# A change to a kernel

A Trainium2 kernel in raw Bass. Each change is traced through the code before it is run; then its result is given, and at the end why.

## The inputs

From the reference program:

~~~python
D_MODEL = 1024
BATCH = 1
SEQ = 512
DEPTH = 2
N_META = 16
BLOCK = 128
A_HEADS = 8
A_HEAD_DIM = 64
IDX_HEADS = 8
IDX_DIM = 64
TOPK_MAX = 256
N_BUCKETS = 32
MAX_DISTANCE = 128
B_HEADS = 4
B_QK_DIM = 128
B_V_DIM = 256
ROPE_BASE = 10000.0
C_HEADS = 16
C_HEAD_DIM = 64
D_FF = 2816
CONV_WIDTH = 3
EPS = 1e-6
A_Q = A_HEADS * A_HEAD_DIM
A_IQ = IDX_HEADS * IDX_DIM
B_QK = B_HEADS * B_QK_DIM
B_V = B_HEADS * B_V_DIM
EVEN_SPLITS = [A_Q, A_Q, A_Q, A_IQ, IDX_DIM, IDX_HEADS, B_QK, B_QK, B_V, B_V]
EVEN_IN = sum(EVEN_SPLITS)
EVEN_OUT = A_Q + B_V
C_W = C_HEADS * C_HEAD_DIM
ODD_IN = 3 * C_W
DEPTH_2 = 1
HEAD_DIM = 64
FOX_HEADS = 4
FOX_W = FOX_HEADS * HEAD_DIM
CONV_W = 256
CONV_K = 3
MLSTM_HEADS = 4
MLSTM_W = MLSTM_HEADS * HEAD_DIM
MLSTM_CHUNK = 64
SWA_Q_HEADS = 8
SWA_KV_HEADS = 2
SWA_W = SWA_Q_HEADS * HEAD_DIM
SWA_KV_W = SWA_KV_HEADS * HEAD_DIM
WINDOW = 128
Q_BLOCK = 128
REL_BUCKETS = 32
REL_MAX_DIST = 128
N_BRANCH = 4
IN_COLS = sum(SPLIT_SIZES)
def setup_inputs(seed=0):
    out = dict(first_inputs(seed))
    for name, value in second_inputs(seed + 1).items():
        if name != "x":
            out[name + "_2"] = value
    return out
def setup_inputs(seed=0):
    import zlib
    import numpy as np
    out = dict(_drawn_inputs(seed))
    spreads = {}
    factors = {'ffn_conv_b': 5.952,
     'fox_q_gain_2': 6.751,
     'fox_k_gain_2': 8.0,
     'mlstm_i_bias_2': 200.0,
     'mlstm_h_gain_2': 3.963,
     'swa_q_gain_2': 8.0,
     'swa_k_gain_2': 8.0,
     'swa_sinks_2': 171.665,
     'rel_bias_2': 2.968}
    for name, (base, spread) in spreads.items():
        noise = np.random.default_rng([zlib.crc32(name.encode()), seed]).standard_normal(out[name].shape)
        drawn = base * np.exp(spread * noise) if base else spread * noise
        out[name] = __import__('jax').numpy.asarray(drawn.astype(out[name].dtype))
    for name, factor in factors.items():
        out[name] = (out[name] * factor).astype(out[name].dtype)
    return out
~~~

## The kernel

This version passes the check below. Parts that the changes do not touch are left out, as marked.

~~~python
from contextlib import ExitStack, contextmanager
import numpy as np
import concourse.bass as bass
from concourse import mybir
F32 = mybir.dt.float32
F32R = mybir.dt.float32r
ALU = mybir.AluOpType
ACT = mybir.ActivationFunctionType
AX_X = mybir.AxisListType.X
P = 128
D = 1024
KB = D // P
# ... lines 13 to 45 left out
        self.sem, self.made, self.read = sem, Count(), {}
# ... lines 47 to 55 left out
class Stage:
    def __init__(self, name, first, units, trips=1):
        self.name, self.first, self.units, self.trips = name, first, units, trips
        self.advance = units // 4 if trips > 1 else 0
        assert trips == 1 or units % 4 == 0
        self.end = first + units * trips
def make_plan():
# ... lines 63 to 69 left out
    add("b_v0", 4), add("b_q0", 2), add("b_k0", 2), add("b_g0", 4)
    add("b_q1", 2), add("b_k1", 2), add("b_v1", 4)
# ... lines 72 to 89 left out
PLAN = make_plan()
# ... lines 91 to 119 left out
def program(nc, xT, w_all, params, consts, extra, sinks, relb1, relb2, scratch, out):
    ctx = ExitStack()
    with ctx:
# ... lines 123 to 128 left out
        ps = ctx.enter_context(nc.psum_tensor("ps", [P, 8, 512], F32))
# ... lines 130 to 193 left out
        sig = {n: signal(n) for n in (
# ... lines 195 to 197 left out
            "idx_dup_read", "p_scores", "p_lo", "p_logits", "p_exp", "p_scaled", "p_turned", "p_copied", "p_av",
# ... lines 199 to 219 left out
        def unit(stage, b, i=0):
            u = stage.first + b
# ... lines 222 to 230 left out
        def pe_first(pe, units, T, before=None, both=False):
            js, ns = unit(*units[3])
            xh, xl = normed(T)
            for group in [(k, units[:3]) for k in range(KB)] + [(k, units[3:]) for k in range(KB)]:
# ... lines 235 to 237 left out
                for stage, b in group[1]:
                    j, n = unit(stage, b)
                    if k == 0:
# ... lines 241 to 243 left out
                        elif stage.first + b >= 4:
# ... lines 245 to 251 left out
                if k == 1 and len(group[1]) == 3 and before is not None:
                    tables_product(pe, dsa_views()["tables"])
                if k == NORM_AT and len(group[1]) == 3:
                    if before is not None:
                        before.take(pe, "pe")
# ... lines 257 to 260 left out
        def three_products(pe, bank, j, k, x, blk, first, last, T=T1):
            for part, (w, x_) in enumerate(((wh, x[0]), (wh, x[1]), (wl, x[0]))):
                for h, (c0, c1) in enumerate(halves(T)):
                    mm = pe.matmul(ps[:, bank + h, 0:c1 - c0], w[:, j, k, :], moving(x_, blk, c0, c1),
                                   start=(first and part == 0), stop=(last and part == 2))
            return mm
        def woven_group(pe, u, k, bank, before, x=None, last=KB - 1, T=T1):
            j, n = u % 4, u // 4 + 1
            if k == 0:
                pe.wait_ge(split_ready[j], n)
                pe.wait_ge(acc_free[before % 4], before // 4 + 1)
            mm = three_products(pe, bank, j, k, x if x else normed(T), k, k == 0, k == last, T)
            if k == last:
                mm.then_inc(unit_done[j], 1)
        def woven_evac(v, u, bank, dst, scale=1.0):
# ... lines 276 to 286 left out
        def pe_units(pe, stage, T, src=None, blocks=tuple(range(KB)), groups=None, only=None, start=0, ready=None):
            sh, sl = src if src else normed(T)
            def body(i):
                for b in (range(stage.units) if only is None else only):
                    j, n = unit(stage, b, i)
                    pe.wait_ge(split_ready[j], n)
                    if stage.first + b >= 4:
# ... lines 294 to 340 left out
        def evac_act(act, stage, T, dst, func, only=None):
# ... lines 342 to 358 left out
        def norm_views(T, both=False):
# ... lines 360 to 376 left out
        def norm_act(act, stage, T, off, gain, first, then=None, both=False):
# ... lines 378 to 401 left out
            j, _ = unit(*first)
# ... lines 403 to 414 left out
        def norm_dve(v, stage, T, off, gain, first, both=False):
# ... lines 416 to 436 left out
            j, _ = unit(*first)
# ... lines 438 to 537 left out
        def ffn_pe(pe, l):
            T, TU = FFN_T[l]
            pe_first(pe, [(PLAN[f"ffn{l}_up0"], b) for b in range(4)], T)
            for c, (m0, n) in enumerate(CHUNKS):
                pe_units(pe, PLAN[f"ffn{l}_up{c}"], T, start=(c == 0))
                before = y_ready.reader("pe").value()
                pe_units(pe, PLAN[f"ffn{l}_down{c}"], TU, (YBLK[TU](Yh), YBLK[TU](Yl)), tuple(range(n)), ready=before)
                y_ready.take(pe, "pe", n)
        def turn_pe(pe, jobs, between=None, base=6, first=0):
            for n, (parts, _) in enumerate(jobs, first):
# ... lines 548 to 576 left out
        def turn_copy(eng, who, jobs, scale=1.0, between=None, base=6, first=0, centred=None):
            c = turn_count.setdefault(who, [0, 0])
            for n, (_, copies) in enumerate(jobs, first):
# ... lines 580 to 583 left out
                if centred is not None and who == "act":
                    eng.wait_ge(turn_done[q].sem, c[q])
                    turn_out[q].by(centred_copy(eng, centred, jobs[n - first], q, base))
# ... lines 587 to 643 left out
        S_BANK, F_BANK, T_BANK, O_AT, M_AT_BANK = 0, 4, 2, 6, 7
# ... lines 645 to 655 left out
        def pairs_pe(pe, cases, p, done=0, fill=None):
            N = len(cases)
            for n in range(N + 2):
                if fill:
                    fill(n, 0)
                if n < N:
                    c = cases[n]
                    if n:
                        pe.wait_ge(sig["p_logits"].sem, done + n)
# ... lines 665 to 689 left out
        def pairs_act(act, cases, p, done=0, fill=None):
            N = len(cases)
            for n in range(N + 2):
                if fill:
                    fill(n, 0)
                if n < N:
                    c, a = cases[n], n % 2
                    R, K = c["R"], c["K"]
                    act.wait_ge(sig["p_logits"].sem, done + n + 1)
# ... lines 699 to 717 left out
        def pairs_dve(v, cases, p, done=0, fill=None, between=None):
            N = len(cases)
            for n in range(N + 2):
                if fill:
                    fill(n, 0)
                if n < N:
# ... lines 724 to 734 left out
                    if c["sink"] is None:
                        sig["p_logits"].by(v.tensor_scalar(p["nm"][0:R, a], p["mx"][0:R, a], -1.0, None, ALU.mult))
                    else:
# ... lines 738 to 741 left out
                        sig["p_logits"].by(v.tensor_tensor(p["es"][:, a], c["sink"], p["nm"][:, a], ALU.add))
# ... lines 743 to 769 left out
            hank = Cut(at)(2048)
            at = cut.at
            V = cut(5 * 512, t=5)
            w = Cut(at)
            onehot, vec = [w(384, rows=33) for _ in range(2)], [w(384, rows=8) for _ in range(2)]
            relu = Cut(at)(4 * 512, a=2, h=2)
            A = cut(1344)
            at = cut.at
            tail = Cut(YW + KB * T1, Yf)
            p = pairs_views(cut, tail, 640)
            w = Cut(at)
            vT, iwT = w(4 * T1, b=4), w(T1)[64:72]
            cap = tail(P)
            split = Cut(cut.at, arena_r)
            TBh, TBl, ident_r = split(2048), split(2048), split(P)
            cut = Cut(split.at)
            iwt, m8, rel = cut(32, t=4), cut(8), [cut(8, rows=33) for _ in range(2)]
            PTm = cut(2 * P, h=2)
            masks = [None]
            for i in range(1, 5):
                a = sum(P * x + META for x in range(1, i))
                masks.append(A[:, a:a + P * i + META])
            heads = lambda t: t.rearrange("p (h c) -> p h c", h=8)
            return dict(q=YBLK[T1](Yf[:, 0:YW])[:, 4:8], k=YBLK[T1](Yf[:, YW:2 * YW])[:, 4:8], iq=iq, ikk=ikk, rq=rq,
                        rk=rk, rvT=rvT, V=V, relu=relu, masks=masks, p=p, vT=vT, iwT=iwT, cap=cap, TBh=heads(TBh),
                        TBl=heads(TBl), TBhl=(TBh, TBl), ident_r=ident_r, iwt=iwt, m8=m8, PTm=PTm,
                        tables=dict(rel=rel, onehot=onehot, vec=vec, hank=hank))
        def head(a, h, c0, c1):
            return a[64 * (h % 2):64 * (h % 2) + 64, h // 2, c0:c1]
        QTILE = [(0, META)] + [(META + P * i, META + P * i + P) for i in range(4)]
        def dsa_cases(d):
            cases = []
            for i, (q0, q1) in enumerate(QTILE):
                R, K = q1 - q0, P * i + META
                for b in range(4):
                    scores, src, tiles = [], [], []
                    for part in range(4):
                        for hh in range(2):
                            h = 2 * b + hh
                            bank = S_BANK + hh if i < 4 or hh == 0 else F_BANK
                            sc = both(bank) if i == 4 else ps[:, bank, :]
                            ql = head(d["q"], h, q0, q1)
                            one = d["ident_r"][0:R, 0:R]
                            if part == 0:
                                src.append(sc[0:R, 0:K])
                            if part == 0 and i:
                                scores.append((sc[0:R, 0:P * i], ql, head(d["k"], h, META, META + P * i), True))
                            if part == 1:
                                scores.append((sc[0:R, P * i:K], ql, head(d["k"], h, 0, META), i in (0, 4)))
                            for TB in (d["TBh"], d["TBl"]):
                                if part == 2 and i:
                                    w = min(2, i) * P
                                    scores.append((sc[0:R, P * i - w:P * i], one, TB[:, h, 2 * P - w:2 * P], False))
                                if part == 3 and i < 2:
                                    a = (P, P - META)[i]
                                    scores.append((sc[0:R, P * i:K], one, TB[0:R, h, a:a + META], False))
                    for s in range(i):
                        tiles.append((P * s, P, [ps[:, T_BANK + hh, P * s:P * s + R] for hh in range(2)],
                                      [d["p"]["PT"][:, hh, P * s:P * s + R] for hh in range(2)],
                                      [d["V"][:, s + 1, P * b + 64 * hh:P * b + 64 * hh + 64] for hh in range(2)]))
                    rows = P if i else META
                    meta = [ps[0:rows, M_AT_BANK, P * hh:P * hh + R] for hh in range(2)]
                    tiles.append((P * i, rows, meta, [d["PTm"][0:rows, hh, 0:R] for hh in range(2)],
                                  [d["V"][0:rows, 0, P * b + 64 * hh:P * b + 64 * hh + 64] for hh in range(2)]))
                    turned = ps[0:rows, M_AT_BANK, 0:2 * P].rearrange("p (h c) -> p h c", h=2)
                    copies = [(d["PTm"][0:rows, :, 0:R], turned[:, :, 0:R])]
                    if i:
                        copies.insert(0, (d["p"]["PT"][:, :, 0:P * i], ps[:, T_BANK:T_BANK + 2, 0:P * i]))
                    add = causal[0:META, 384:384 + META] if i == 0 else d["masks"][i]
                    cases.append(dict(R=R, K=K, scores=scores, src=src, add=[add, add], tiles=tiles, copies=copies,
                                      yh=YBLK[T1](Yh)[:, b, q0:q1], yl=YBLK[T1](Yl)[:, b, q0:q1], sink=None))
            return cases
        def dsa_turns(d):
            iw = [(d["iwT"][:, QTILE[i][0]:QTILE[i][1]], 8 * (i - 1), 64) for i in range(1, 5)]
            return [(iw, [(P, (0, 32), d["iwt"])])]
        def dsa_v_jobs(d):
            return [([(d["vT"][:, b, q0:q1], P * b) for b in range(4)], [(q1 - q0, (0, 512), d["V"][0:q1 - q0, i])])
                    for i, (q0, q1) in enumerate(QTILE)]
        AFILL = PLAN["a_v"].first
        BFILL = PLAN["b_v0"].first
# ... lines 850 to 855 stand in the diff
            d = dsa_views()
            pe_first(pe, [(PLAN["a_iq"], b) for b in range(4)], T1, before=sig["v_copied"])
            pe_units(pe, PLAN["a_small"], T1)
            for tick in range(TICKS):
                u = AFILL + tick // KB
                if tick == 10:
                    wait_evacuated(pe, PLAN["a_small"])
                    turn_pe(pe, dsa_turns(d), base=0)
                    for h, (c0, c1) in enumerate(halves(T1)):
                        mm = pe.matmul(ps[64:128, 2 + h, 0:264], ident[0:64, 0:64], d["ikk"][0:64, c0:c1], start=True,
                                       stop=True)
                    sig["idx_dup"].by(mm)
                if tick in INDEX:
                    m = INDEX[tick]
                    i, b = m // 4 + 1, m % 4
                    if m == 0:
                        turned_all(pe, "pe")
                        sig["idx_dup_read"].take(pe, "pe")
                    if m >= 2:
                        pe.wait_ge(sig["idx_relu"].sem, m - 1)
                    for hh in range(2):
                        mm = pe.matmul(ps[:, 2 * (m % 2) + hh, 0:P * i], head(d["iq"], 2 * b + hh, *QTILE[i]),
                                       d["ikk"][64 * hh:64 * hh + 64, META:META + P * i], start=True, stop=True)
                    sig["idx"].by(mm)
                if tick in VTURN:
                    if VTURN[tick] == 0:
                        pe.wait_ge(sig["idx_relu"].sem, 16)
                    turn_pe(pe, [dsa_v_jobs(d)[VTURN[tick]]], base=0, first=VTURN[tick])
                woven_group(pe, u, tick % KB, a_bank(u), u - 2 if u >= AFILL + 2 else u - 3)
            turned_all(pe, "pe")
            sig["tb_lo"].take(pe, "pe")
            def fill(n, part):
                if part:
                    return
                if n < 16:
                    u = BFILL + n // 2
                    for k in range(4 * (n % 2), 4 * (n % 2) + 4):
                        woven_group(pe, u, k, F_BANK, u - 1 if n >= 2 else u - 2)
                if n == 0:
# ... lines 895 to 900 stand in the diff
            split_after(act, PLAN["a_iq"], range(4))
            a = EXTRA["cap"][0]
            act.dma_start(d["cap"], extra[:, a:a + P]).then_inc(tables_landed.sem, 16)
            split_after(act, PLAN["a_small"], range(1))
            for tick in range(TICKS):
                if tick == 4:
                    tables_copy(act, d["tables"]["hank"], d["TBhl"][0])
                    act.preload_act_table_set("natural_log_exp_and_others")
                    act.wait_ge(cst_landed, 16)
                    act.activation(d["ident_r"], ident, ACT.Copy)
                if tick == 10:
                    turn_copy(act, "act", dsa_turns(d), 8 ** -0.5 * 64 ** -0.5, base=0)
                if tick in INDEX:
                    m = INDEX[tick]
                    i = m // 4 + 1
                    act.wait_ge(sig["idx"].sem, m + 1)
                    if m >= 2:
                        act.wait_ge(sig["idx_added"].sem, 2 * (m - 1))
                    sig["idx_relu"].by(act.activation(d["relu"][:, m % 2, :, 0:P * i],
                                                      ps[:, 2 * (m % 2):2 * (m % 2) + 2, 0:P * i], ACT.Relu))
                if tick in VTURN:
                    act.wait_ge(sig["idx_added"].sem, 32)
                    turn_copy(act, "act", [dsa_v_jobs(d)[VTURN[tick]]], base=0, first=VTURN[tick])
                if tick % KB == KB - 1:
                    woven_split(act, AFILL + tick // KB)
            pairs_act(act, dsa_cases(d), d["p"], 0, lambda n, part: n % 2 and n < 16 and not part and woven_split(act, BFILL + n // 2))
        def dsa_dve(v):
            d = dsa_views()
            evac_units(v, PLAN["a_iq"], T1, d["iq"])
            j, n = unit(PLAN["a_small"], 0)
            v.wait_ge(unit_done[j], n)
            r, w = cols(rs_view(T1), T1), ps[:, 2 * j:2 * j + 2, 0:264]
            v.tensor_tensor(cols(d["ikk"][0:64], T1), w[0:64], r[0:64], ALU.mult)
            v.tensor_tensor(cols(d["iwT"], T1), w[64:72], r[64:72], ALU.mult).then_inc(acc_free[j], 1)
            ROUNDS = (KEEP - META) // 8
            def top_k(i, r0, r1):
                rest = d["masks"][i][:, 0:P * i]
                if r0 == 0:
                    diag = rest[:, P * (i - 1):P * i]
                    dve.by(v.tensor_tensor(diag, diag, d["cap"], ALU.min))
                    dve.last(v)
                for _ in range(r0, r1):
                    dve.by(v.max(d["m8"], rest))
                    dve.last(v)
                    dve.by(v.match_replace(rest, d["m8"], rest, TAKEN))
                    dve.last(v)
                if r1 == ROUNDS:
                    dve.by(v.tensor_scalar(rest, rest, TAKEN_LIMIT, NEG, ALU.is_gt, ALU.mult))
                    dve.by(v.memset(d["masks"][i][:, P * i:P * i + META], 0.0))
                    dve.last(v)
                    if i == 1:
                        dve.by(v.tensor_tensor(rest, rest, causal[:, 384:512], ALU.add))
                        dve.last(v)
            dst = [(d["vT"], 1.0), (d["q"], 64 ** -0.5), (d["k"], 1.0)]
            for tick in range(TICKS):
                if tick == 4:
                    tables_split(v, d["tables"]["hank"], *d["TBhl"])
                    v.wait_ge(tables_landed.sem, 16)
                if tick == 10:
                    turn_copy(v, "dve", dsa_turns(d), base=0)
                    sig["idx_dup"].take(v, "dve")
                    sig["idx_dup_read"].by(v.tensor_copy(cols(d["ikk"][64:128], T1), ps[64:128, 2:4, 0:264]))
                    turned_all(v, "dve")
                if tick in INDEX:
                    m = INDEX[tick]
                    i, b = m // 4 + 1, m % 4
                    A = d["masks"][i][:, 0:P * i]
                    if m == 15:
                        v.memset(d["V"][:, 0], 0.0)
                        v.memset(d["p"]["L"][:, 1, 1, 192:640], 0.0)
                    v.wait_ge(sig["idx_relu"].sem, m + 1)
                    for hh in range(2):
                        r, w = d["relu"][:, m % 2, hh, 0:P * i], d["iwt"][:, i - 1, 2 * b + hh:2 * b + hh + 1]
                        if b == 0 and hh == 0:
                            ins = v.tensor_scalar(A, r, w, None, ALU.mult)
                        else:
                            ins = v.scalar_tensor_tensor(out=A, in0=r, scalar=w, in1=A, op0=ALU.mult, op1=ALU.add)
                        sig["idx_added"].by(ins)
                        sig["idx_added"].last(v)
                    if 4 <= m < 8:
                        top_k(1, (0, 4, 8, 11)[m - 4], (4, 8, 11, 14)[m - 4])
                    elif m >= 8:
                        top_k(2, (0, 2, 4, 6, 8, 10, 12, 13)[m - 8], (2, 4, 6, 8, 10, 12, 13, 14)[m - 8])
                if tick in VTURN:
                    turn_copy(v, "dve", [dsa_v_jobs(d)[VTURN[tick]]], base=0, first=VTURN[tick])
                if tick % KB == KB - 1:
                    b = tick // KB
                    woven_evac(v, AFILL + b, a_bank(AFILL + b), dst[b // 4][0][:, b % 4, :], dst[b // 4][1])
                if tick >= 74 and tick % 2 == 0:
                    r = (tick - 74) // 2
                    top_k(3, r, r + 1 if tick < 94 else ROUNDS)
            turned_all(v, "dve")
            made = [(d["rvT"], b) for b in range(4)] + [(d["rq"], 0), (d["rq"], 1), (d["rk"], 0), (d["rk"], 1)]
            def fill(n, part):
                if n % 2 and n < 16 and part == 0:
                    a, b = made[n // 2]
                    woven_evac(v, BFILL + n // 2, F_BANK, a[:, b, :])
            pairs_dve(v, dsa_cases(d), d["p"], 0, fill, lambda n: n < 7 and top_k(4, 2 * n, 2 * n + 2))
        class Fill:
            def __init__(self, do, groups):
                self.do, self.left = do, iter(groups)
            def __call__(self, n):
                for _ in range(n):
                    self.do(*next(self.left))
        def ret_views():
            cut = Cut()
            q, k = cut(2 * T1, b=2), cut(2 * T1, b=2)
            vT1 = Cut(0)(4 * T1, b=4)
            AT = cut(2 * TRI, b=2)
            vT0 = Cut(5 * T1)(4 * T1, b=4)
            V, G = cut(5 * 512, t=5), cut(4 * T1, b=4)
            cos, sin, decay, rt = cut(T1), cut(T1), cut(2 * T1, b=2), cut(T1)
            q1, k1 = cut(2 * T1, b=2), cut(2 * T1, b=2)
            sq, t, sums, rot = cut(2 * T1, b=2), cut(2 * T1, b=2), cut(4, q=2), cut(P)
            sd = Cut(YW + KB * T1, Yf)(T1)
            return dict(qk=((q, k), (q1, k1)), vT=(vT0, vT1), AT=AT, V=V, G=G, cos=cos, sin=sin, decay=decay, rt=rt,
                        sq=sq, t=t, sums=sums, rot=rot, sd=sd)
# ... lines 1018 to 1024 stand in the diff
            else:
                names = [("a_out", 8, 4), ("b_g1", 4, KB)]
            return [(PLAN[n].first + b, k, ks) for n, units, ks in names for b in range(units) for k in range(ks)]
        def ret_block(g, i):
            return 4 * (1 - g) + i
        def ret_fill_pe(pe, u, k, ks):
            before = PLAN["b_g0"].first + 2 if u == PLAN["b_q1"].first else u - 1
            if ks == KB:
                woven_group(pe, u, k, R_FILL, before)
            else:
                woven_group(pe, u, k, R_FILL, before, (YBLK[T1](Yh), YBLK[T1](Yl)), ks - 1)
        def ret_fill_act(act, u, k, ks):
            if k == ks - 1:
                woven_split(act, u)
        def ret_fill_dve(v, u, k, ks):
            if k < ks - 1:
                return
            d = ret_views()
            q1, k1 = d["qk"][1]
            for name, dst in (("b_q1", q1), ("b_k1", k1), ("b_v1", d["vT"][1]), ("b_g1", d["G"])):
                b = u - PLAN[name].first
                if 0 <= b < PLAN[name].units:
                    woven_evac(v, u, R_FILL, dst[:, b, :])
            b = u - PLAN["a_out"].first
            if 0 <= b < PLAN["a_out"].units:
                v.wait_ge(unit_done[u % 4], u // 4 + 1)
                x = cols(X[:, b, :], T1)
                v.tensor_tensor(x, ps[:, R_FILL:R_FILL + 2, 0:264], x, ALU.add).then_inc(acc_free[u % 4], 1)
        def rot_pe(pe, d, g, n, bank):
            x = d["qk"][g][n // 2][:, n % 2, :]
            for h, (c0, c1) in enumerate(halves(T1)):
                mm = pe.matmul(ps[:, bank + h, 0:c1 - c0], d["rot"], x[:, c0:c1], start=True, stop=True)
            sig["rot_made"].by(mm)
        def rot_dve(v, d, g, n, bank):
            x = d["qk"][g][n // 2][:, n % 2, :]
            dve.by(v.tensor_tensor(d["rt"], x, d["cos"], ALU.mult))
            dve.last(v)
            v.wait_ge(sig["rot_made"].sem, 4 * g + n + 1)
            dve.by(v.tensor_tensor(cols(x, T1), ps[:, bank:bank + 2, 0:264], cols(d["sin"], T1), ALU.mult))
            dve.last(v)
            sig["rot_done"].by(v.tensor_tensor(x, d["rt"], x, ALU.add))
            sig["rot_done"].last(v)
        def ret_score(pe, d, g, n):
            hh, s, c0, c1 = RET_PIECES[n]
            q, k = d["qk"][g]
            R = KEYTILE[s][1]
            if n >= 2:
                pe.wait_ge(sig["ret_a"].sem, 12 * g + n - 1)
            sig["ret_s"].by(pe.matmul(ps[0:R, n % 2, 0:c1 - c0], k[:, hh, P * s:P * s + R], q[:, hh, c0:c1],
                                      start=True, stop=True))
        def ret_av(pe, d, g, i):
            hh, b = i // 2, i % 2
            bank = R_OUT + 2 * b
            if b == 0:
                pe.wait_ge(sig["ret_a"].sem, 12 * g + 6 * hh + 6)
            if 4 * g + i >= 2:
                pe.wait_ge(sig["ret_t"].sem, 4 * g + i - 1)
            for s in range(5):
                for h, (h0, h1) in enumerate(halves(T1)):
                    c0 = max(P * s, h0)
                    if c0 < h1:
                        a, R = TILE_AT[s] + c0 - P * s, KEYTILE[s][1]
                        mm = pe.matmul(ps[:, bank + h, c0 - h0:264], d["V"][0:R, s, 256 * hh + P * b:256 * hh + P * b + P],
                                       d["AT"][0:R, hh, a:a + h1 - c0], start=(s == 0), stop=(s == (2, 4)[h]),
                                       skip_group_check=True)
            sig["ret_o"].by(mm)
        def ret_var(pe, d, g, hh):
            pe.wait_ge(sig["ret_sum"].sem, 2 * g + hh + 1)
            if hh == 0:
                pe.wait_ge(sig["ret_a"].sem, 12 * g + 12)
            else:
                pe.wait_ge(sig["ret_std"].sem, 2 * g + 1)
            for h, (c0, c1) in enumerate(halves(T1)):
                mm = pe.matmul(ps[:, h, 0:264], ones, d["sq"][:, 0, c0:c1], start=True, stop=True)
            sig["ret_var"].by(mm)
# ... lines 1100 to 1110 stand in the diff
                if n >= 2:
                    pe.wait_ge(sig["rot_done"].sem, n - 1)
                rot_pe(pe, d, 0, n, ROT_BANK[n])
        def ret_pe(pe, g, fill):
            d = ret_views()
            if g == 0:
                pe.wait_ge(sig["rot_done"].sem, 3)
            else:
                pe.wait_ge(sig["rot_done"].sem, 8)
                pe.wait_ge(sig["ret_std"].sem, 2)
            fill(2)
            if g:
                pe.wait_ge(acc_free[(PLAN["b_v1"].end - 1) % 4], (PLAN["b_v1"].end - 1) // 4 + 1)
            turn_pe(pe, v_jobs(d["vT"][g], d["V"], T1, 4), lambda n: fill(2) if n < 4 else None, base=0)
            fill(4)
            turned_all(pe, "pe")
            pe.wait_ge(sig["rot_done"].sem, 4 * g + 4)
            if g:
                pe.wait_ge(tables_landed.sem, RET_TABLES[1])
            for n in range(12):
                ret_score(pe, d, g, n)
                fill(2)
                if n in (8, 10):
                    if g == 0 and n == 8:
                        wait_evacuated(pe, PLAN["b_g0"])
                    if g == 0 and n == 10:
                        pe.wait_ge(sig["rot_done"].sem, 4)
                    ret_av(pe, d, g, (n - 8) // 2)
            fill(2)
            ret_var(pe, d, g, 0)
            fill(6)
            ret_av(pe, d, g, 2)
            fill(2)
            ret_av(pe, d, g, 3)
            fill(4)
            ret_var(pe, d, g, 1)
            fill(4)
            for n in range(4):
                if g == 0:
                    if n == 0:
                        pe.wait_ge(sig["ret_std"].sem, 2)
                        pe.wait_ge(acc_free[(PLAN["b_k1"].end - 1) % 4], (PLAN["b_k1"].end - 1) // 4 + 1)
                    elif n == 1:
                        pe.wait_ge(sig["ret_t"].sem, 4)
                    else:
                        pe.wait_ge(sig["rot_done"].sem, 4 + n - 1)
                    rot_pe(pe, d, 1, n, ROT_BANK[n])
                fill(2)
        def ret_square(act, d, g, i):
            act.wait_ge(sig["ret_o"].sem, 4 * g + i + 1)
            bank = R_OUT + 2 * (i % 2)
            sig["ret_sq"].by(act.activation(cols(d["sq"][:, i % 2], T1), ps[:, bank:bank + 2, 0:264], ACT.Square))
        def ret_root(act, d, g, hh):
            act.wait_ge(sig["ret_var"].sem, 2 * g + hh + 1)
            if g or hh:
                act.wait_ge(sig["ret_t"].sem, 4 * g + 2 * hh)
            rsqrt(act, sig["ret_std"], cols(d["sd"], T1), ps[:, 0:2, 0:264], eps[:, 0:1], 1 / 256)
        def ret_hi(act, d, g, hh):
            for b in range(2):
                act.wait_ge(sig["ret_y"].sem, 4 * g + 2 * hh + b + 1)
                sig["ret_hi"].by(act.activation(YBLK[T1](Yh)[:, ret_block(g, 2 * hh + b)], d["t"][:, b], ACT.Copy))
        def ret_silu(act, d, hh):
            for b in (2 * hh, 2 * hh + 1):
                u = PLAN["b_g1"].first + b
                act.wait_ge(acc_free[u % 4], u // 4 + 1)
                sig["gate_act"].by(act.activation(d["G"][:, b, :], d["G"][:, b, :], ACT.Silu))
        def ret_first_act(act):
            d = ret_views()
            for name, dst, n in (("cos", d["cos"], T1), ("sin", d["sin"], T1), ("rot", d["rot"], P),
                                 ("decay", d["decay"].rearrange("p b t -> p (b t)"), 2 * T1)):
                a = EXTRA[name][0]
                act.dma_start(dst, extra[:, a:a + n]).then_inc(tables_landed.sem, 16)
            evac_act(act, PLAN["b_g0"], T1, d["G"], ACT.Silu)
        def ret_act(act, g, fill):
            d = ret_views()
            act.preload_act_table_set("natural_log_exp_and_others")
            if g:
                act.wait_ge(sig["ret_a"].sem, 12)
                a = EXTRA["decay"][0] + 2 * T1
                act.dma_start(d["decay"].rearrange("p b t -> p (b t)"), extra[:, a:a + 2 * T1])\
# ... lines 1191 to 1244 left out
        def ret_first_dve(v):
            d = ret_views()
            v.wait_ge(tables_landed.sem, RET_TABLES[0])
            for n in range(4):
                woven_evac(v, PLAN["b_g0"].first + n, G0_BANK[n], d["G"][:, n, :])
                rot_dve(v, d, 0, n, ROT_BANK[n])
        def ret_dve(v, g, fill):
# ... lines 1252 to 1272 left out
            for n in range(4):
                if g == 0:
                    rot_dve(v, d, 1, n, ROT_BANK[n])
# ... lines 1276 to 1279 left out
        def b_out_pe(pe):
# ... lines 1281 to 1285 left out
            for ks in (range(4), range(4, 6), range(6, 8)):
                pe.wait_ge(sig["ret_lo"].sem, ks[-1] + 1)
                for b in range(4):
                    u = st.first + b
# ... lines 1290 to 1311 left out
        CQK = PLAN["c_qk"]
# ... lines 1313 to 1338 left out
        def stick_group(pe, u, k):
            c = CQK.first + u
            woven_group(pe, c, k, UB, c - 1 if u else c - 4)
# ... lines 1342 to 1356 left out
        def stick_z(pe, n):
# ... lines 1358 to 1360 left out
            if x == 0:
                before, filled = unit(CQK, 2 * b + 1)
                pe.wait_ge(acc_free[before], filled)
# ... lines 1364 to 1485 left out
        def stick_evac(v, u):
            q_k = stick_qk(u // 2)[u % 2]
            woven_evac(v, CQK.first + u, UB, q_k[:, ::-1] if u % 2 else q_k, 1.0 if u % 2 else 64 ** -0.5)
        def stick_dve(v):
# ... lines 1490 to 1501 left out
            for n in range(STEPS + 2):
# ... lines 1503 to 1505 left out
                if n < STEPS:
                    w, keep, rest = STEP_WIDTH[x], d["keep"][x], d["rest"][x]
                    v.wait_ge(sig["s_made"].sem, n + 1)
                    for hh in range(2):
                        for at, k, first in STEP_SCANS[x]:
                            r = rest[:, hh * w + at:hh * w + at + k]
                            dve.by(v.tensor_tensor_scan(r, r, d["start"][:, first:first + k], 0.0, ALU.mult, ALU.add))
# ... lines 1513 to 1523 left out
        WOVEN = PLAN["woven"].first
        WOVEN_GROUPS = [(WOVEN + u, k) for u in range(PLAN["woven"].units) for k in range(KB)]
        def fill_bank(u):
            return F_BANK + (u - WOVEN) % 2
        def fill_pe(pe, u, k):
            before = u - 2 if u >= WOVEN + 2 else max(x for x in range(WOVEN) if x % 4 == F_BANK // 2)
            woven_group(pe, u, k, fill_bank(u), before, T=T2)
# ... lines 1531 to 1607 left out
        def fox_cases(d):
            cases = []
            for t in range(4):
                for b in range(2):
# ... lines 1612 to 1618 left out
                    tiles = [(P * s, P, [ps[:, T_BANK + hh, P * s:P * s + P] for hh in range(2)],
# ... lines 1620 to 1622 left out
                    cases.append(dict(
                        R=P, K=K, scores=scores, src=[ps[:, hh, 0:K] for hh in range(2)],
                        add=[d["NC"][:, 2 * b + hh, 0:K] for hh in range(2)], tiles=tiles,
                        copies=[(d["f_PT"][:, :, 0:K], ps[:, T_BANK:T_BANK + 2, 0:K])],
# ... lines 1627 to 1911 left out
        def swa_cases(d):
            cases = []
            sink = d["sink"].rearrange("p (a b) -> p b a", a=2)
            for b in range(4):
                for t in range(4):
# ... lines 1917 to 1922 left out
                    tiles = [(P * a, P, [ps[:, T_BANK + hh, P * a:P * a + P] for hh in range(2)],
# ... lines 1924 to 1926 left out
                    cases.append(dict(
                        R=P, K=K, scores=scores, src=[ps[:, hh, 0:K] for hh in range(2)],
                        add=[d["TB"][:, b + 4 * hh, 0:K][:, ::-1] for hh in range(2)], tiles=tiles,
                        copies=[(d["s_PT"][:, :, 0:K], ps[:, T_BANK:T_BANK + 2, 0:K])], sink=sink[:, b],
# ... lines 1931 to 2008 left out
        def merge_pe(pe):
# ... lines 2010 to 2014 left out
            before = y_ready.reader("pe").value()
# ... lines 2016 to 2019 left out
            u = PLAN["merge_out"].first
            ready = [(b, range(0, 6)) for b in range(4)] + [(b, range(6, 8)) for b in range(4)]
            for b, ks in ready + [(b, range(8)) for b in range(4, 8)]:
                for k in ks:
                    if b == 0:
                        pe.wait_ge(y_ready.sem, before + k + 1)
                    woven_group(pe, u + b, k, 2 * ((u + b) % 4), u + b - 4, (d["hi"], d["lo"]), T=T2)
# ... lines 2027 to 2237 left out
def lay_weights(a):
# ... lines 2239 to 2278 left out
    first = np.concatenate([a["w_fox_out_2"][0], a["w_conv_out_2"][0]], 0)
    second = np.concatenate([a["w_mlstm_out_2"][0], a["w_swa_out_2"][0][order]], 0)
    for i in range(4):
        for b in range(4):
            many(w, 3340 + 1024 * b + 256 * i, 2)
        many(first, 256 * i, 2), many(second, 256 * i, 2)
# ... lines 2285 to 2330 left out
~~~

## The check

Each version is built for the chip and then run in the instruction-level simulator with its race detector on. The run must end, and the outputs must be finite and agree with the reference within bounds. A version can fail by a data race, a semaphore race, a deadlock, NaN or inf, wrong values, a read of memory that it has not written, or a refusal by the build. The simulator fills memory that was never written with NaN and refuses most reads of bytes that still belong to an earlier tile.

## Change 1, to the kernel above

~~~diff
--- before.py
+++ after.py
@@ -850,6 +850,7 @@
         TICKS = 12 * KB
         INDEX = {12 + 4 * m: m for m in range(16)}
         VTURN = {78 + 3 * n: n for n in range(5)}
+        G0_BANK = (F_BANK, T_BANK, F_BANK, T_BANK)
         def a_bank(u):
             return F_BANK + 2 * ((u - AFILL) % 2)
         def dsa_pe(pe):
@@ -895,6 +896,12 @@
                     pe.wait_ge(acc_free[(BFILL - 1) % 4], (BFILL - 1) // 4 + 1)
                 if n == 16:
                     pe.wait_ge(acc_free[(BFILL + 7) % 4], (BFILL + 7) // 4 + 1)
+                if n >= 20:
+                    u = PLAN["b_g0"].first
+                    if n == 20:
+                        pe.wait_ge(sig["p_logits"].sem, 20)
+                    for k in range(4 * (n - 20), 4 * (n - 20) + 4):
+                        woven_group(pe, u, k, G0_BANK[0], u - 1)
             pairs_pe(pe, dsa_cases(d), d["p"], 0, fill)
         def dsa_act(act):
             d = dsa_views()
@@ -1018,7 +1025,7 @@
         R_FILL, R_OUT = 2, 4
         RET_PIECES = [(hh, *p) for hh in range(2) for p in PIECES]
         RET_TABLES = (16 + 64, 16 + 80)
-        G0_BANK, ROT_BANK = (2, 4, 2, 4), (0, 6, 0, 6)
+        ROT_BANK = (0, 6, 0, 6)
         def ret_groups(g):
             if g == 0:
                 names = [("b_q1", 2, KB), ("b_k1", 2, KB), ("b_v1", 4, KB)]
@@ -1100,11 +1107,10 @@
         def ret_first_pe(pe):
             d = ret_views()
             u = PLAN["b_g0"].first
-            pe.wait_ge(sig["p_logits"].sem, 20)
             for n in range(4):
                 if n == 1:
                     pe.wait_ge(sig["p_lo"].sem, 20)
-                for k in range(KB):
+                for k in range(KB if n else 0):
                     woven_group(pe, u + n, k, G0_BANK[n], u + n - 2 if n >= 2 else u - 1)
                 if n == 0:
                     pe.wait_ge(tables_landed.sem, RET_TABLES[0])
~~~

### Trace

1. Hunks in order.
- Hunk 1: `G0_BANK` becomes `(F_BANK, T_BANK, F_BANK, T_BANK)`, that is (4, 2, 4, 2), defined before `dsa_pe`.
- Hunk 2: the PE `fill` at n >= 20 waits `p_logits` 20 and issues unit 0 of `b_g0` into bank `G0_BANK[0]`.
- Hunk 3: the old `G0_BANK` (2, 4, 2, 4) is dropped; `ROT_BANK` is kept.
- Hunk 4: `ret_first_pe` loses its `p_logits` wait and skips the matmuls for n = 0.

2. Name and trip count. `F_BANK` and `T_BANK` are set at `S_BANK, F_BANK, T_BANK, ... = 0, 4, 2, 6, 7`, above the new definition. `dsa_cases` makes 5 * 4 = 20 cases and `pairs_pe` runs `range(N + 2)`, so n = 0..21. At n = 20 the k values are 0..3, at n = 21 they are 4..7. All eight blocks are issued once, since `if part: return` drops other calls.

3. Is bank pair 4/5 free at n = 20? For i = 4 the scores of hh = 1 use `both(bank)` at `F_BANK`, so cases 16..19 occupy it. `p_logits` 20 is the same count style that guards score reuse (`done + n`), so it covers case 19. The earlier fill user is BFILL+7; its evacuation is awaited at n == 16 and again by `before` = u - 1. The remaining pair work at n = 20, 21 (turns in 2/3 and 7, outputs in 6) leaves 4/5 alone, so the open accumulation group is not cleared.

4. Could the new wait block? The twentieth `p_logits` comes from DVE at case n = 19, which needs the scores already issued. The weights: ACT calls `woven_split(act, BFILL + n // 2)` up to n = 15. The body of `woven_split` is left out. With four slots per `u % 4`, unit BFILL+8 would be prepared after BFILL+4, around n = 9. No cycle shows.

5. The removed `p_logits` wait protected rotation bank 0 and bank 4. PE has now passed it at n = 20, before `ret_first_pe`, so program order on the PE queue keeps it. Rotation bank 6 keeps the `p_lo` 20 wait at n == 1.

6. `ret_first_pe` trips:
- n = 0: no matmul group, then the table wait and the rotation into bank 0.
- n = 1: unit 1 into bank 2. The pair phase used bank 2 for the turns; the old unit 0 entered it at the same place, after `pairs_pe`. The lines with the `p_copied` wait are left out.
- n = 2: bank 4, `before` = unit 0, which held bank 4.
- n = 3: bank 2, `before` = unit 1, which held bank 2.
DVE reads `ps` through `woven_evac(v, PLAN["b_g0"].first + n, G0_BANK[n], ...)`, so it follows the new table.

7. Who enters banks 2/3 next? `ret_pe(pe, 0, ...)` calls `fill(2)` with `R_FILL` = 2. The first group of `ret_groups(0)` is `b_q1` unit 0, and `ret_fill_pe` uses `before = PLAN["b_g0"].first + 2 if u == PLAN["b_q1"].first`. That line is unchanged. Under the old table unit 2 was the last in bank 2; now unit 2 sits in bank 4 and unit 3 is the last in bank 2. Does another wait cover unit 3's evacuation?

8. PE waits between unit 3's matmuls and the fill: `rot_done` >= 2 (n = 3), then `rot_done` >= 3 in `ret_pe`. DVE order is evac 0, rot 0, evac 1, rot 1, evac 2, rot 2 (count 3), evac 3, rot 3 (count 4). So count 3 arrives before evac 3. `acc_free` of unit 2 arrives even earlier. `split_ready` for `b_q1` unit 0 concerns the slot of `b_g0` unit 0 (plan distance 4), so nothing visible ties it to evac 3; the body of `evac_act` is left out. `wait_evacuated(pe, PLAN["b_g0"])` stands only at n == 8 of the scores, after many fills.

9. The consequence: PE writes bank 2 with `start=True` for `b_q1` while DVE may still be reading unit 3 from 2/3 in `woven_evac`. The Trainium skill's PSUM page says accesses by two engines to one bank and quadrant need a semaphore and otherwise raise a collision. None orders this pair. DVE does rot 2 and then evac 3, while PE is released at the end of rot 2, so overlap is likely and not merely formal.

10. The later R_OUT use of bank 4 still comes after `wait_evacuated`, and turns at base 0 lie outside this question. `b_k1` and later fills chain through u - 1.

11. Forecast: the moved unit 0 itself is ordered. The bank swap leaves the first `b_q1` fill waiting on the wrong unit, so an unordered PE write against a DVE read in bank 2/3 is met first, reported as a data race; wrong values in gate block 3 would be the alternative appearance.

Verdict before the run: it fails with a data race (chance of passing: 5 in 100).

### Result

The version failed with a data race.

~~~text
PsumBankConflict: PSUM bank conflict (core 0): DVE READ(ps) and the earlier PE WRITE(ps) both use PSUM bank 2, partitions 0-31, and nothing orders them: the earlier instruction is PE instruction #1881 and engine DVE is only synchronized with PE instructions through #1868.
Prior Instruction I-2200 :  PE Matmult out=[dt.float32@ps_set+1024:[[4096, 128], [1, 264]]] in=[dt.float32r@Hh_set+640:[[5120, 128], [1, 264]], dt.float32r@wl_set+1152:[[4096, 128], [1, 128]]] start_tensor_calc=False stop_tensor_calc=False tile_size=(128, 128) tile_position=(0, 0) 
Current Instruction I-14963 : DVE TensorTensor wait:S[unit_done0]>=8 out=[dt.float32@arena_set+8976:[[17040, 128], [1, 528]]] in=[dt.float32@ps_set+1024:[[4096, 128], [512, 2], [1, 264]], dt.float32@Yf_set+4224:[[10240, 128], [1, 528]]] op=AluOpType.mult  update:S[acc_free0]++1
~~~

## Trying a fix

Steps 7 to 9 found it. The DVE read waiting `unit_done0` >= 8 evacuates `b_g0` unit 3 from bank 2; PE #1881 belongs to `b_q1` unit 0, released by unit 2's evacuation. The reader is ordered only through #1868. The first fill must wait for unit 3, its direct predecessor.

~~~diff
--- before.py
+++ after.py
@@ -1036,5 +1036,5 @@
             return 4 * (1 - g) + i
         def ret_fill_pe(pe, u, k, ks):
-            before = PLAN["b_g0"].first + 2 if u == PLAN["b_q1"].first else u - 1
+            before = u - 1
             if ks == KB:
                 woven_group(pe, u, k, R_FILL, before)
~~~

`b_q1` follows `b_g0` in the plan, so `u - 1` is unit 3, the last user of bank 2; its `acc_free` increment follows the DVE read. DVE reaches that evacuation after the third rotation, whose matmuls PE has already issued, so no cycle appears. Bank 4 keeps `wait_evacuated` before `ret_av`. The report came after units 0 to 2 were evacuated, so their hazards seem clear; a later fault in left-out lines remains a small risk. Chance of passing: 94 in 100.

The patched version passed the check.

The run confirms that the version passes once `b_q1` unit 0 waits for `b_g0` unit 3; the patched version was not run on a chip. The patch cures the fault: `u - 1` orders that fill after the read that raced. It keeps the moved unit 0 and the new table, and gives up only the overlap of the first fill with unit 3's evacuation, which was the race. The printed lines show no second place to mend.

## Why change 1 failed

The deciding rule, stated by both the message and the Trainium skill's PSUM page, is that two engines' accesses to one bank and quadrant must be ordered. Before the change, `first + 2` named the last user of bank 2, and unit 3 sat in bank 4, guarded by `wait_evacuated`. A chip would be harmed: `start=True` at k = 0 can overwrite gate block 3 before its read, and an overlap raises `PSUM_COLLISION`. Neither is shown by a chip run.

The trace in hindsight. The forecast of the trace was right. Steps 7 and 8 decided it, and the message confirms the pair in step 9. It also settles the doubt in step 8 about an unseen ordering through `split_ready` or `evac_act`: none covered this read. Step 4's timing, "around n = 9", rested on the left-out body of `woven_split`, and step 6 noted the unseen `p_copied` lines. The patched version keeps the moved unit 0 and the new table, so the doubts in steps 3 to 6 lead to no fault in that simulator run.

To carry over. When a change permutes the PSUM banks of a run of units, recompute for every later writer of each bank which unit used it last, and check that the hard-coded predecessor in its wait names that unit, or that another wait orders the writer after that unit's evacuation.
